# A change to a kernel

A Trainium2 kernel in raw Bass. Each change is traced through the code before it is run; then its result is given, and at the end why.

## The inputs

From the reference program:

~~~python
D_MODEL = 1024
BATCH = 1
SEQ = 512
DEPTH = 2
GRID_W = 64
CTX_LEN = 256
E_CONV = 768
CONV_WIDTH = 31
E_FOURIER = 512
FOURIER_GROUPS = 4
E_REC = 768
REC_HEADS = 6
REC_KEY = E_REC // REC_HEADS
REC_VAL = E_REC // REC_HEADS
CHUNK = 32
N_BRANCH = 3
EPS = 1e-6
K_MAX = 1.0 - 1e-6
_SPLIT_SIZES = (E_CONV, E_CONV, E_CONV,
                E_FOURIER, E_FOURIER,
                E_REC, E_REC, E_REC, E_REC, E_REC,
                N_BRANCH * D_MODEL)
D_IN = 3 * E_CONV + 2 * E_FOURIER + 5 * E_REC + N_BRANCH * D_MODEL
kernel_name = "hybrid_conv_fourier_hgrn2_dit_block"
_drawn_inputs = setup_inputs
def setup_inputs(seed: int = 0) -> dict:
    key = jax.random.key(seed)
    ks = jax.random.split(key, 24)
    def nrm(k, shape, scale):
        return jax.random.normal(k, shape, jnp.float32) * scale
    return {
        "x": nrm(ks[0], (BATCH, SEQ, D_MODEL), 1.0),
        "c": nrm(ks[1], (BATCH, D_MODEL), 1.0),
        "ctx": nrm(ks[2], (BATCH, CTX_LEN, D_MODEL), 1.0),
        "c_ctx": nrm(ks[3], (D_MODEL,), 1.0),
        "w_ada": nrm(ks[4], (DEPTH, D_MODEL, 3 * D_MODEL), 0.5 * D_MODEL ** -0.5),
        "b_ada": nrm(ks[5], (DEPTH, 3 * D_MODEL), 0.02),
        "norm_g": 1.0 + nrm(ks[6], (DEPTH, D_MODEL), 0.02),
        "w_in": nrm(ks[7], (DEPTH, D_MODEL, D_IN), D_MODEL ** -0.5),
        "conv_w": nrm(ks[8], (DEPTH, CONV_WIDTH, 1, E_CONV), CONV_WIDTH ** -0.5),
        "conv_b": nrm(ks[9], (DEPTH, E_CONV), 0.02),
        "conv_ln_g": 1.0 + nrm(ks[10], (DEPTH, E_CONV), 0.02),
        "conv_ln_b": nrm(ks[11], (DEPTH, E_CONV), 0.02),
        "rec_lb": nrm(ks[12], (2, DEPTH, E_REC), 0.5),
        "rec_norm_g": 1.0 + nrm(ks[13], (DEPTH, E_REC), 0.02),
        "w_pa": nrm(ks[14], (DEPTH, E_CONV, D_MODEL), E_CONV ** -0.5),
        "w_pb": nrm(ks[15], (DEPTH, E_FOURIER, D_MODEL), E_FOURIER ** -0.5),
        "w_pc": nrm(ks[16], (DEPTH, E_REC, D_MODEL), E_REC ** -0.5),
        "w_out": nrm(ks[17], (DEPTH, D_MODEL, D_MODEL), D_MODEL ** -0.5),
        "final_g": 1.0 + nrm(ks[18], (D_MODEL,), 0.02),
    }
def setup_inputs(seed=0):
    import zlib
    import numpy as np
    out = dict(_drawn_inputs(seed))
    spreads = {}
    factors = {'ctx': 8.0,
     'c_ctx': 8.0,
     'b_ada': 3.797,
     'norm_g': 7.487,
     'conv_b': 8.0,
     'conv_ln_g': 21.452,
     'conv_ln_b': 23.277,
     'rec_lb': 2.737,
     'rec_norm_g': 8.0,
     'final_g': 8.497}
    for name, (base, spread) in spreads.items():
        noise = np.random.default_rng([zlib.crc32(name.encode()), seed]).standard_normal(out[name].shape)
        drawn = base * np.exp(spread * noise) if base else spread * noise
        out[name] = __import__('jax').numpy.asarray(drawn.astype(out[name].dtype))
    for name, factor in factors.items():
        out[name] = (out[name] * factor).astype(out[name].dtype)
    return out
~~~

## The kernel

This version passes the check below. Parts that the changes do not touch are left out, as marked.

~~~python
from contextlib import ExitStack
import numpy as np
import concourse.bass as bass
from concourse import mybir
P = 128
D_MODEL = 1024
DEPTH = 2
NX = 512
NCTX = 256
T_ALL = NX + NCTX
GRID_W = 64
E_CONV = 768
E_FOURIER = 512
E_REC = 768
TAPS = 31
PAD = TAPS // 2
EPS = 1e-6
K_MAX = 1.0 - 1e-6
KD = D_MODEL // P
JC = E_CONV // P
GF = E_FOURIER // P
HR = E_REC // P
CHUNK = 128
SUB = 32
LEVELS = [0, 1, 2, 4, 8, 16, 32, 64]
NLEV = len(LEVELS)
# ... lines 27 to 32 stand in the diff
ALU = mybir.AluOpType
ACT = mybir.ActivationFunctionType
VPL = 242
V_NORM, V_BADA, V_CW, V_CB, V_LG, V_LB, V_RG = 0, 8, 32, 218, 224, 230, 236
V_RLB = DEPTH * VPL
# ... lines 38 to 40 left out
D_XC, D_XS = 0, 4 * NX
D_CC, D_CS = 8 * NX, 8 * NX + 2 * NCTX
D_CH = 8 * NX + 4 * NCTX
NPOS = KD // 2 * (NX // GRID_W + GRID_W)
NDFT = D_CH + 2 * P
K_ID, K_SEL, K_MSK, K_ASEL = 0, P, 7 * P, 7 * P + SUB
NCONST = 7 * P + SUB + 4
N_B, N_PB, N_R, N_CZ, N_C, N_PC, N_PA, N_O = 2 * GF, 2 * KD, 4 * HR, HR, 5 * JC, 2 * (KD - JC), 2 * KD, KD
U_B = 0
U_PB = U_B + N_B
U_R = U_PB + N_PB
U_CZ = U_R + N_R
U_C = U_CZ + N_CZ
U_PC = U_C + N_C
U_PA = U_PC + N_PC
U_O = U_PA + N_PA
N_UNITS = U_O + N_O
KB, KC_, KA = E_FOURIER // P, E_REC // P, E_CONV // P
def build(nc, x_in, pos_in, vec_in, const_in, mask_in, dft_in, w_b, w_r, w_cz, w_c, w_g, w_pa, w_pb, w_pc, w_o, w_ada, out):
    ctx = ExitStack()
    with ctx:
        def sb(name, shape, dt=F32):
            return ctx.enter_context(nc.sbuf_tensor(name, shape, dt))
        def sem(name):
            return ctx.enter_context(nc.semaphore(name))
        hh = sb("hh", [P, KD, T_ALL], F32R)
        hl = sb("hl", [P, KD, T_ALL], F32R)
        raw = sb("raw", [P, 2, 1024])
        whi = sb("whi", [P, 2, 1024], F32R)
        wlo = sb("wlo", [P, 2, 1024], F32R)
        vec = sb("vec", [P, NVEC])
        const = sb("const", [P, NCONST])
        masks = sb("masks", [P, NMASK, SUB], I32)
        onecol = sb("onecol", [P, 64])
        cstat = sb("cstat", [P, KD, 32])
        ctmp = sb("ctmp", [P, 2 * KD])
        adat = sb("adat", [P, 24, 2])
        coef = sb("coef", [P, KD, 2])
# ... lines 79 to 87 stand in the diff
        ctx.enter_context(nc.sbuf_tensor("work_area", [P, WORK_KB * 256 + 8], F32))
        def at(name, kb, shape, dt=F32):
            t = nc.alloc_sbuf_tensor_at(name, shape, dt, offset=w0 + int(kb * 1024))
            assert int(kb * 1024) + int(np.prod(shape[1:])) * 4 <= WORK_KB * 1024, name
            return t
        y = at("y", 0, [P, KD, T_ALL])
        pos = at("pos", 0, [P, NPOS])
        sq_h = at("sq_h", 16, [P, 2, T_ALL])
        dft_raw = at("dft_raw", 0, [P, NDFT])
# ... lines 97 to 100 left out
        dch = at("dch", 48, [P, NDFT], F32R)
        dcl = at("dcl", 69, [P, NDFT], F32R)
# ... lines 103 to 105 left out
        ht = at("ht", 88, [P, 2, T_ALL])
# ... lines 107 to 133 left out
        ach = at("ach", 24, [P, JC, T_ALL], F32R)
        acl = at("acl", 42, [P, JC, T_ALL], F32R)
# ... lines 136 to 153 left out
        outb = at("outb", 48, [P, KD, NX])
# ... lines 155 to 157 left out
        aux = ctx.enter_context(nc.psum_tensor("aux", [P, 2048], F32))
        x_keep = nc.dram_tensor("x_keep", [P, KD, T_ALL], F32, kind="Internal").ap()
        raw_full = [sem("raw_full0"), sem("raw_full1")]
        vec_in_s, const_s, mask_s, x_s, pos_s, dft_s = [sem(n) for n in ("vec_loaded", "const_loaded", "masks_loaded", "x_loaded", "pos_loaded", "dft_loaded")]
# ... lines 162 to 166 left out
        x_ready, h_ready = sem("x_ready"), sem("h_ready")
        ada_mm, ada_rowed, ada_tmm, ada_t = sem("ada_rows_multiplied"), sem("ada_rows_out"), sem("ada_columns_multiplied"), sem("ada_ready")
        sq_ready, sq_used = sem("squares_ready"), sem("squares_summed")
        stat_mm, stat_v, stat_s, stat_r = sem("mean_summed"), sem("variance_ready"), sem("root_ready"), sem("scale_ready")
        bc_mm, bc_used = sem("scale_spread"), sem("spread_used")
        ht_ready, hf_ready = sem("normed_ready"), sem("operand_hi_ready")
        dft_h, dft_ready = sem("dft_rounded"), sem("dft_split")
# ... lines 174 to 193 left out
            def add(self, ins, s=None, v=None):
                if s is None:
                    self.n += 1
                    s, v = self.s, self.base + self.n
                self.signals.append((s, v))
                return ins.then_inc(s, 1)
# ... lines 200 to 205 left out
        def tokens(l):
            return T_ALL if l == 0 else NX
        def halves(t):
            return [(0, NX), (NX, T_ALL)] if t == T_ALL else [(0, NX)]
        def segs(t):
            return [(0, 0, NX), (1, NX, T_ALL)] if t == T_ALL else [(0, 0, NX)]
        def half0(l, u):
            return (l * N_UNITS + u) // 2
        class Unit:
            def __init__(self, half, k=0):
                self.half, self.slot = half + k // 2, k % 2
                self.n = self.half * 2 + self.slot
# ... lines 218 to 221 left out
        BCN = [1, 6, 1, 1, 1, 6, 1, 1, 1]
        sq0 = [sum(SQN[:i]) for i in range(10)]
        bc0 = [sum(BCN[:i]) for i in range(10)]
        def fresh(i):
# ... lines 226 to 233 stand in the diff
            def load(u, src, first=False):
                n = src.shape[-1]
                if not first:
                    wait(sp, split, u.n - 1)
# ... lines 238 to 245 left out
            for l in range(DEPTH):
# ... lines 247 to 249 left out
                with sp.Fori(1 if l == 0 else 0, GF) as g:
                    for k in range(2):
                        load(Unit(half0(l, U_B) + g, k), w_b[l, g * 2 + k])
# ... lines 253 to 267 left out
                for d in range(JC, KD):
                    load(Unit(half0(l, U_PC) + d - JC, 0), w_g[l, 2, d])
                    load(Unit(half0(l, U_PC) + d - JC, 1), w_pc[l, d])
                with sp.Fori(0, KD) as d:
                    load(Unit(half0(l, U_PA) + d, 0), w_g[l, 0, d])
                    load(Unit(half0(l, U_PA) + d, 1), w_pa[l, d])
                def next_ada(kc):
                    for b in range(2):
                        sp.dma_start(ada_w[b][:, :, kc, :], w_ada[1, b, :, :, kc, :]).then_inc(ada_full[b], 16)
                for k in range(2):
# ... lines 278 to 291 stand in the diff
        def _(pool):
            def split_unit(u, n=1024):
                s = u.slot
                wait(pool, raw_full[s], u.half * 16 + 16)
                wait(pool, unit_mm, u.n - 1)
                pool.sem_inc(passed["pool"], 1)
                nc.gpsimd.tensor_scalar(whi[:, s, 0:n], raw[:, s, 0:n], 1.0, 0.0, ALU.mult, ALU.add).then_inc(rounded, 1)
                wait(pool, rounded, u.n + 1)
                nc.gpsimd.tensor_tensor(wlo[:, s, 0:n], raw[:, s, 0:n], whi[:, s, 0:n].bitcast(F32), ALU.subtract).then_inc(split, 1)
            for l in range(DEPTH):
# ... lines 302 to 304 left out
                with pool.Fori(1 if l == 0 else 0, GF) as g:
                    for k in range(2):
                        split_unit(Unit(half0(l, U_B) + g, k))
# ... lines 308 to 313 left out
                with pool.Fori(0, JC // 2) as m:
                    for s in range(2):
                        for k in range(4):
                            split_unit(Unit(half0(l, U_C) + m * 5, 5 * s + k))
                        split_unit(Unit(half0(l, U_C) + m * 5, 5 * s + 4), KC_ * P)
                with pool.Fori(0, KD - JC) as d:
                    split_unit(Unit(half0(l, U_PC) + d, 0))
                    split_unit(Unit(half0(l, U_PC) + d, 1), KC_ * P)
                split_unit(Unit(half0(l, U_PA), 0))
                split_unit(Unit(half0(l, U_PA), 1), KA * P)
                for k in range(JC):
                    pool.wait_ge(ac_h, (2 * l + 1) * HR + k + 1)
                    t = tokens(l)
                    nc.gpsimd.tensor_tensor(acl[:, k, 0:t], tm[:, k % 2, 0:t], ach[:, k, 0:t].bitcast(F32), ALU.subtract).then_inc(ca_l, 1)
                with pool.Fori(1, KD) as d:
                    split_unit(Unit(half0(l, U_PA) + d, 0))
                    split_unit(Unit(half0(l, U_PA) + d, 1), KA * P)
# ... lines 331 to 334 left out
        def _(pe):
            def begin(u):
                wait(pe, split, u.n + 1)
                wait(pe, unit_out, u.n - 1)
            def streamed_unit(u, t, nk=KD, rh=hh, rl=hl):
                wait(pe, rounded, u.n + 1)
                wait(pe, unit_out, u.n - 1)
                for last, pairs in ((False, ((whi, rh), (whi, rl))), (True, ((wlo, rh),))):
                    if last:
                        wait(pe, split, u.n + 1)
                    for kc in range(nk):
                        for n, (a, b) in enumerate(pairs):
                            for (c0, c1) in halves(t):
                                ins = nc.tensor.matmul(ps[u.slot][:, c0:c1], a[:, u.slot, kc * P:(kc + 1) * P], b[:, kc, c0:c1],
                                                       start=(kc == 0 and n == 0 and not last), stop=(last and kc == nk - 1))
                ins.then_inc(unit_mm, 1)
            def part(u, t, kcs, nk=KD, rh=hh, rl=hl, ready=None):
                ins = None
                for kc in kcs:
                    if ready is not None:
                        wait(pe, ready[0], ready[1] + kc + 1)
                    for n, (a, b) in enumerate(((whi, rh), (whi, rl), (wlo, rh))):
                        for (c0, c1) in halves(t):
                            ins = nc.tensor.matmul(ps[u.slot][:, c0:c1], a[:, u.slot, kc * P:(kc + 1) * P], b[:, kc, c0:c1],
                                                   start=(kc == 0 and n == 0), stop=(kc == nk - 1 and n == 2))
                if nk - 1 in kcs:
                    ins.then_inc(unit_mm, 1)
            def unit(u, t, nk=KD, rh=hh, rl=hl, ready=None):
                begin(u)
                part(u, t, range(nk), nk, rh, rl, ready)
            def ada(l, b):
# ... lines 366 to 371 left out
                for k4 in range(KD // 2):
                    for q in range(4):
                        kc = (q % 2) * (KD // 2) + k4
                        ins = nc.tensor.matmul(aux[32 * q:32 * q + 32, 1536:2048], cstat[:, kc, :], ada_w[b][:, q // 2, kc, :],
                                               start=(k4 == 0), stop=(k4 == KD // 2 - 1))
                ins.then_inc(ada_mm, 1)
                pe.wait_ge(ada_rowed, n + 1)
                pe.wait_ge(const_s, 16)
                for b4 in range(4):
                    ins = nc.tensor.matmul(aux[:, 1536 + 4 * b4:1540 + 4 * b4], ada_row[:, b4 * P:(b4 + 1) * P], asel, start=True, stop=True)
# ... lines 382 to 388 stand in the diff
            def sums(i, tiles, w, src, ready, col_of=lambda k: 0, squares=True):
                wait(pe, bc_used, bc0[i])
                for k in range(tiles):
                    ins = sum_tile(k, tiles, w, src(k), ready, col_of(k))
                    if squares:
                        ins.then_inc(sq_used, 1)
                if not squares:
                    ins.then_inc(stat_mm, 1)
# ... lines 397 to 416 stand in the diff
                wait(pe, unit_out, Unit(half0(l, U_B) + g, 0).n + 1)
                wait(pe, bulo, G + 1)
                wait(pe, abt, G)
                pe.wait_ge(dft_ready, l + 1)
                for c in range(chunks(l)):
                    for n, (a, b) in enumerate(((buh, dch), (buh, dcl), (bul, dch))):
                        ins = nc.tensor.matmul(aux[:, 256 * c:256 * c + 256], a[:, c * P:(c + 1) * P], b[:, D_CH:D_CH + 2 * P], start=(n == 0), stop=(n == 2))
                ins.then_inc(dft1_mm, 1)
            def dft2(l, g):
                G = l * GF + g
                wait(pe, alo_s, G + 1)
                for (o, n, first, cnt, dc, ds) in ((1024, NX, 0, 4, D_XC, D_XS), (1536, NCTX, 4, 2, D_CC, D_CS)):
# ... lines 429 to 431 left out
                    for (c, p, q) in steps:
                        a = (ahi, ahi, alo)[q]
                        b = (dch, dcl, dch)[q]
                        b0 = (dc, ds)[p] + c * n
                        a0 = (first + c) * 256 + p * P
                        ins = nc.tensor.matmul(aux[:, o:o + n], a[:, a0:a0 + P], b[:, b0:b0 + n],
                                               start=((c, p, q) == steps[0]), stop=((c, p, q) == steps[-1]))
                ins.then_inc(dft2_mm, 1)
            def recurrence(l, h, us):
# ... lines 441 to 444 left out
                def level(n):
# ... lines 446 to 459 left out
                    for c in range(nch):
                        if m < 64:
                            for q in range(4):
                                tb = c * CHUNK + q * SUB
                                dst = aux[32 * q:32 * q + 32, o + c * SUB:o + (c + 1) * SUB]
# ... lines 465 to 474 left out
                        else:
                            c0 = c * CHUNK
                            nc.tensor.matmul(aux[0:64, o + c * 64:o + (c + 1) * 64], kk[:, 0, c0:c0 + 64], qq[:, 0, c0 + 64:c0 + 128], start=True, stop=True)
                            ins = nc.tensor.matmul(aux[64:128, o + c * 64:o + (c + 1) * 64], kk[:, 1, c0 + 64:c0 + 128], qq[:, 1, c0:c0 + 64], start=True, stop=True)
                    ins.then_inc(lvl_mm, 1)
                todo = [(u, tt, kc) for (u, tt) in us for kc in range(KD)]
                def fill(n):
                    for _ in range(min(n, len(todo))):
                        u, tt, kc = todo.pop(0)
                        if kc == 0:
                            begin(u)
                        part(u, tt, [kc])
# ... lines 487 to 489 left out
                for c in range(6):
                    ins = nc.tensor.transpose(aux[:, A + c * P:A + (c + 1) * P], stv[:, c * P:(c + 1) * P], ident)
# ... lines 492 to 499 left out
                for d, order, o in ((0, FWD, B), (1, BWD, A)):
# ... lines 501 to 505 left out
                    for n, c in enumerate(order):
                        ins = nc.tensor.transpose(aux[:, o + n * P:o + (n + 1) * P], kk[:, d, c * P:(c + 1) * P], ident)
                    ins.then_inc(k_tr, 1)
                fill(3)
                for d, order, o in ((0, FWD, B), (1, BWD, A)):
                    wait(pe, kt_s, 2 * H + 1 + d)
                    for n, c in enumerate(order):
                        ins = nc.tensor.matmul(aux[:, o + n * P:o + (n + 1) * P], kt[:, d, n, :], vt[:, c, :], start=True, stop=True)
# ... lines 514 to 517 left out
                for c in range(nch):
# ... lines 519 to 523 left out
                    for n, (a, b) in enumerate(terms):
                        ins = nc.tensor.matmul(aux[:, B + c * P:B + (c + 1) * P], a, b, start=(n == 0), stop=(n == len(terms) - 1))
                ins.then_inc(o_mm, 1)
                fill(len(todo))
            def merge(l, hb, nk, rh, rl):
                t = tokens(l)
                streamed_unit(Unit(hb, 0), t)
                streamed_unit(Unit(hb, 1), t, nk, rh, rl)
            for l in range(DEPTH):
                t = tokens(l)
# ... lines 534 to 544 stand in the diff
                for kc in range(KD):
                    for u in first:
                        part(u, t, [kc], ready=(h_ready, l * KD))
# ... lines 548 to 555 stand in the diff
                    dft2(l, g - 1)
                    unit(Unit(half0(l, U_B) + g, 1), t)
                    dft1(l, g)
                streamed_unit(Unit(half0(l, U_PB), 0), t)
                dft2(l, GF - 1)
# ... lines 561 to 572 left out
                sums(i0 + 1, HR, w, lambda k: sq_r[:, k % 2, :], (sq_ready, sq0[i0 + 1]), col_of=lambda k: k)
                u5 = Unit(half0(l, U_CZ), 5)
                begin(u5)
                part(u5, t, range(0, KD - HR))
                for r in range(HR):
                    spread_rows(i0 + 1, r, w, stc, (stat_r, fresh(i0 + 1) + 1))
                    part(u5, t, [KD - HR + r])
                with pe.Fori(0, JC // 2) as m:
                    for s in range(2):
                        for k in range(4):
                            streamed_unit(Unit(half0(l, U_C) + m * 5, 5 * s + k), t)
                        pe.wait_ge(ac_l, (l + 1) * HR)
                        streamed_unit(Unit(half0(l, U_C) + m * 5, 5 * s + 4), t, KC_, ach, acl)
# ... lines 586 to 608 stand in the diff
                with pe.Fori(1, KD // 2 - 1) as d:
                    for k in range(2):
                        streamed_unit(Unit(half0(l, U_O) + d, k), t)
                    x_sums(i, w, (d - 1) * 2)
                if l == 0:
                    ada(1, 0)
                    ada(1, 1)
                for k in range(2):
                    streamed_unit(Unit(half0(l, U_O) + KD // 2 - 1, k), t)
# ... lines 618 to 624 stand in the diff
        @block.scalar
        def _(act):
            own = Done(act, act_done)
            def take(u, *ops):
                wait(act, unit_mm, u.n + 1)
# ... lines 630 to 633 left out
            def copy_to(dst, src, f=ACT.Copy, **kw):
# ... lines 635 to 637 left out
            def ada(l, b):
# ... lines 639 to 641 left out
                nc.scalar.activation(ada_row[:, :], aux[:, 1536:2048], ACT.Copy).then_inc(ada_rowed, 1)
            def squares(i, tiles, w4, dst, src, ready=None):
                for k in range(tiles):
                    if ready is not None:
                        wait(act, ready[0], ready[1] + k + 1)
                    wait(act, sq_used, sq0[i] + k - 1)
# ... lines 648 to 654 stand in the diff
                    u = Unit(hb, k)
                    wait(act, p_done, s)
                    take(u, copy_to(dst[:, 0:t], ps[u.slot][:, 0:t], f))
            def operand(n0, k, t, dst_h):
                act.wait_ge(tm_s, n0 + k + 1)
                nc.scalar.activation(dst_h[:, k, 0:t], (t1 if (n0 // HR) % 2 == 0 else tm)[:, k % 2, 0:t], ACT.Copy).then_inc(ac_h, 1)
# ... lines 661 to 663 left out
            own.all_but()
            nc.scalar.activation(ctmp[:, :], vec[:, V_CC:V_CC + 2 * KD], ACT.Sigmoid).then_inc(c_ready, 1)
            for l in range(DEPTH):
                t = tokens(l)
# ... lines 668 to 674 stand in the diff
                act.wait_ge(sq_used, sq0[i0 + 1])
                act.wait_ge(ada_t, 3 * l + 2)
                act.dma_start(dft_raw[:, :], dft_in).then_inc(dft_s, 16)
                act.wait_ge(x_ready, (l + 1) * KD)
                act.dma_start(x_keep, x[:, :, :]).then_inc(x_kept, 16)
                for k in range(KD):
                    act.wait_ge(ht_ready, l * KD + k + 1)
# ... lines 682 to 692 stand in the diff
                    wait(act, dft1_mm, l * GF + g)
                    take(u, copy_to(bur[:, 0:t], ps[u.slot][:, 0:t]), copy_to(buh[:, 0:t], ps[u.slot][:, 0:t]))
                def take_bz(g):
                    u = Unit(half0(l, U_B) + g, 1)
                    wait(act, abt, l * GF + g)
                    take(u, copy_to(bz[:, 0:t], ps[u.slot][:, 0:t], ACT.Silu))
                def take_dft1(g):
# ... lines 700 to 704 left out
                    nc.scalar.activation(ar[:, 0:n], aux[:, 0:n], ACT.Copy)
                    nc.scalar.activation(ahi[:, 0:n], aux[:, 0:n], ACT.Copy).then_inc(a_out, 1)
                def round_fourier(g):
# ... lines 708 to 710 left out
                    nc.scalar.activation(abh[:, g, 0:t], bt[:, 0:t], ACT.Copy).then_inc(abh_s, 1)
# ... lines 712 to 742 left out
                def take_vt(h):
# ... lines 744 to 746 left out
                    nc.scalar.activation(vt[:, :, :].rearrange("p c v -> p (c v)"), aux[:, 0:T_ALL], ACT.Copy).then_inc(vt_s, 1)
                def mix(h, n):
# ... lines 749 to 755 left out
                    nc.scalar.activation(km[:, n % 2, 0:t], rows(kk, 0, [2 * m, t // (2 * m)], [T_ALL + m, 2], [1, m]), ACT.Copy).then_inc(km_s, 1)
                def take_kt(h):
                    H = h + l * HR
                    for d, o in ((0, 1024), (1, 0)):
                        wait(act, k_tr, 2 * H + d + 1)
                        wait(act, ds_mm, 2 * H)
                        nc.scalar.activation(kt[:, d, :, :].rearrange("p c v -> p (c v)"), aux[:, o:o + 5 * P], ACT.Copy).then_inc(kt_s, 1)
                def take_o(h):
# ... lines 764 to 767 left out
                    nc.scalar.activation(ot[:, h, 0:t], aux[:, 1024:1024 + t], ACT.Copy).then_inc(o_out, 1)
# ... lines 769 to 791 left out
                squares(i0 + 1, HR, t, sq_r, lambda k: ot[:, k, 0:t])
                take_cz(4)
                root(i0 + 1, t // 4)
                take_cz(5)
                for k in range(HR):
                    operand(2 * l * HR, k, t, ach)
                s8 = 24 * l + 8
                with act.Fori(0, JC // 2) as m:
                    for s in range(2):
                        def uu(k):
                            return Unit(half0(l, U_C) + m * 5, 5 * s + k)
                        for k, (dst, f) in enumerate(((sg, ACT.Sigmoid), (av, ACT.Copy))):
# ... lines 804 to 809 left out
                        for k, (dst, f) in ((3, (gst, ACT.Sigmoid)), (4, (pst, ACT.Copy))):
                            wait(act, p_done, m * 2 + (s + s8))
                            take(uu(k), copy_to(dst[:, 0:t], ps[uu(k).slot][:, 0:t], f))
                merge(l, half0(l, U_PC), s8 + JC, gst, pst)
                squares(i0 + 3, JC, t, sq_l, lambda k: cu[:, k, 0:t], ready=(xc_s, l * JC))
                u = Unit(half0(l, U_PC) + 1, 0)
                act.wait_ge(p_done, s8 + JC + 1)
                take(u, copy_to(gst[:, 0:t], ps[0][:, 0:t], ACT.Sigmoid))
                root(i0 + 3, t // 4)
                u = Unit(half0(l, U_PC) + 1, 1)
                take(u, copy_to(pst[:, 0:t], ps[1][:, 0:t]))
                for k in range(JC + 1):
# ... lines 822 to 826 left out
                    if k > 0:
                        operand((2 * l + 1) * HR, k - 1, t, ach)
                s16 = 24 * l + 16
                merge(l, half0(l, U_PA), s16, gst, pst)
                act.wait_ge(ca_l, (l + 1) * JC)
                def gate_ada(kc):
                    act.dma_start(ada_w[2][:, :, kc, :], w_ada[l, 2, :, :, kc, :]).then_inc(ada_full[2], 16)
                gate_ada(0)
                with act.Fori(1, KD) as d:
                    gate_ada(d)
                    merge(l, half0(l, U_PA) + d, d + s16, gst, pst)
                act.dma_start(x[:, :, :], x_keep).then_inc(x_back, 16)
                for k in range(KD):
                    act.wait_ge(p_done, s16 + 8)
                    nc.scalar.activation(hh[:, k, 0:t], y[:, k, 0:t], ACT.Copy).then_inc(hf_ready, 1)
# ... lines 842 to 844 left out
                def take_o_unit(hb, k, dv):
# ... lines 846 to 850 left out
                    for (i, c0, c1) in segs(t):
                        ins = nc.scalar.activation(oxs[:, k, c0:c1], ps[u.slot][:, c0:c1], ACT.Copy, scale=adat[:, 16 + dv, i:i + 1])
                    ins.then_inc(unit_out, 1)
                def square(k, dv):
                    wait(act, x_ready, KD * (l + 1) + dv + 1)
                    wait(act, sq_used, sq0[i0 + 4] + dv - 1)
                    if not isinstance(dv, int):
                        held()
                    nc.scalar.activation(sq_h[:, k, 0:t], x[:, dv, 0:t], ACT.Square).then_inc(sq_ready, 1)
# ... lines 860 to 874 left out
            root(8, NX // 4)
# ... lines 876 to 880 left out
        def _(dve):
            own = Done(dve, dve_done)
            add = own.add
            tt, ts, stt = nc.vector.tensor_tensor, nc.vector.tensor_scalar, nc.vector.scalar_tensor_tensor
# ... lines 885 to 891 left out
            def ada(l, b):
                n = 3 * l + b
                dve.wait_ge(ada_tmm, n + 1)
                ins = tt(rows(adat, 16 * b, [8, 2], [2, 4], [1, 2]), rows(aux, 1536, [2, 2], [4, 4], [1, 2]),
# ... lines 896 to 898 left out
                else:
                    add(ins)
                    own.all_but()
                    add(ts(coef[:, :, :], adat[:, 8:16, :], 1.0, None, ALU.add))
                    own.all_but()
                    add(tt(coef[:, :, :], coef[:, :, :], rows(vec, l * VPL + V_NORM, [1, KD], [0, 2]), ALU.mult), ada_t, n + 1)
            def variance(i, w, count, eps, root=True):
                if root:
# ... lines 907 to 916 stand in the diff
                if first:
                    add(tt(y[:, d, 0:t], g_[:, 0:t], p_[:, 0:t], ALU.mult), p_done, None)
                else:
                    add(tt(p_[:, 0:t], g_[:, 0:t], p_[:, 0:t], ALU.mult))
# ... lines 921 to 936 left out
            add(tt(rows(cstat, 0, [32, KD], [1, 2]), rows(ctmp, 0, [2, KD], [1, 2]), rows(vec, V_CC, [2, KD], [1, 2]), ALU.mult), lb_r)
            add(tt(lbw[:, 3, :], lbw[:, 1, :], lbw[:, 2, :], ALU.add))
            own.all_but()
            add(nc.vector.reciprocal(lbw[:, 4, :], lbw[:, 3, :]))
            own.all_but()
            add(tt(lbw[:, 5, :], lbw[:, 1, :], lbw[:, 4, :], ALU.mult))
            add(tt(lbw[:, 6, :], lbw[:, 2, :], lbw[:, 4, :], ALU.mult))
# ... lines 944 to 949 left out
            for l in range(DEPTH):
                add(ts(oml[:, l, :, :], l2(7 - l), -1.0, 1.0, ALU.mult, ALU.add))
            dve.wait_ge(x_s, 16)
            dve.wait_ge(pos_s, 16)
            for k in range(KD):
                nr = NX // GRID_W
                p_ap = rows(pos, k * nr, [1, nr], [0, GRID_W]) if k < KD // 2 else rows(pos, KD // 2 * nr + (k - KD // 2) * GRID_W, [0, nr], [1, GRID_W])
                xk = x[:, k, 0:NX].rearrange("p (r c) -> p r c", c=GRID_W)
                add(tt(xk, xk, p_ap, ALU.add), x_ready)
            for l in range(DEPTH):
# ... lines 960 to 979 stand in the diff
                        for (i, c0, c1) in segs(T_ALL):
                            ins = stt(hl[:, k - 1, c0:c1], ht[:, (k - 1) % 2, c0:c1], adat[:, k - 1, i:i + 1], hh[:, k - 1, c0:c1].bitcast(F32), ALU.add, ALU.subtract)
                        add(ins, h_ready, l * KD + k)
                w = t // 4
                own.all_but()
                dve.sem_inc(bc_used, 1)
                for n in range(4):
                    a, b = NDFT * n // 4, NDFT * (n + 1) // 4
                    dve.wait_ge(dft_h, 4 * l + n + 1)
                    ins = tt(dcl[:, a:b], dft_raw[:, a:b], dch[:, a:b].bitcast(F32), ALU.subtract)
                    if n == 3:
                        add(ins, dft_ready, l + 1)
                def split_bu(g):
                    wait(dve, unit_out, Unit(half0(l, U_B) + g, 0).n + 1)
                    wait(dve, dft1_mm, l * GF + g)
                    add(tt(bul[:, 0:t], bur[:, 0:t], buh[:, 0:t].bitcast(F32), ALU.subtract), bulo)
                def gate_fourier(g):
# ... lines 997 to 1000 left out
                    add(tt(bt[:, 0:t], aux[:, 1024:1024 + t], bz[:, 0:t], ALU.mult), abt)
# ... lines 1002 to 1019 left out
                def head(h, hb_v):
# ... lines 1021 to 1023 left out
                    for d in range(2):
                        add(ts(kk[:, d, :], sig[:, d, :], oml[:, l, d, bass.ds(h, 1)] if not isinstance(h, int) else oml[:, l, d, h:h + 1],
                               K_MAX, ALU.mult, ALU.min))
                    own.all_but()
                    add(ts(ff[:, :, :], kk[:, :, :], -1.0, 1.0, ALU.mult, ALU.add))
# ... lines 1029 to 1032 left out
                    add(tt(qq[:, :, 0:t], rows(stq, 0, [0, 2], [1, t]), ff[:, :, 0:t], ALU.mult), q_ready, H * NLEV + 1)
                    def place(n):
# ... lines 1035 to 1037 left out
                        if m < 32:
                            src = aux[:, o:o + nch * SUB].rearrange("p (c t) -> p c t", t=SUB)
# ... lines 1040 to 1043 left out
                            if m == 0:
                                add(tt(dst, src, rows(const, K_MSK, [0, nch], [1, SUB]), ALU.mult), lvl_used, H * (NLEV - 1) + n + 1)
# ... lines 1046 to 1048 left out
                            if m == 16:
                                own.all_but()
                                for q in range(4):
                                    add(ts(sc[32 * q:32 * q + 32, 0:nch, 32 * q:32 * q + 32],
                                           near[32 * q:32 * q + 32, 0:nch * SUB].rearrange("p (c t) -> p c t", t=SUB), 1.0, None, ALU.mult))
                        elif m == 32:
                            for q in range(4):
                                r = q ^ 1
                                ins = ts(sc[32 * q:32 * q + 32, 0:nch, 32 * r:32 * r + 32],
                                         aux[32 * q:32 * q + 32, o:o + nch * SUB].rearrange("p (c t) -> p c t", t=SUB), 1.0, None, ALU.mult)
                            add(ins, lvl_used, H * (NLEV - 1) + n + 1)
                        else:
                            for q in range(2):
                                r = 1 - q
                                ins = ts(sc[64 * q:64 * q + 64, 0:nch, 64 * r:64 * r + 64],
                                         aux[64 * q:64 * q + 64, o:o + nch * 64].rearrange("p (c t) -> p c t", t=64), 1.0, None, ALU.mult)
                            add(ins, sc_s, H + 1)
                    def widen(n):
# ... lines 1067 to 1071 left out
                        add(tt(k_ap, k_ap, rows(src, 1, [nb - 1, 2], [2, nb // 2], [0, m]), ALU.mult), k_ready, H * NLEV + n + 1)
                        add(tt(q_ap, q_ap, rows(src, 0, [nb + 1, 2], [2, t // (2 * m)], [0, m]), ALU.mult), q_ready, H * NLEV + n + 1)
                        add(tt(tl[2 * m][:, :, :], rows(src, 0, [nb, 2], [2, nb // 2]), rows(src, 1, [nb, 2], [2, nb // 2]), ALU.mult))
# ... lines 1075 to 1080 left out
                    for n in range(5):
                        for d, order, o in ((0, FWD, 1024), (1, BWD, 0)):
                            if n == 0:
                                wait(dve, ds_mm, 2 * H + d + 1)
                                add(ts(st[:, d, 0, :], aux[:, o:o + P], 1.0, None, ALU.mult))
                            else:
                                own.all_but(1)
                                c = order[n]
                                ins = stt(st[:, d, n, :], st[:, d, n - 1, :], tl[128][:, d, c:c + 1], aux[:, o + n * P:o + (n + 1) * P], ALU.mult, ALU.add)
# ... lines 1090 to 1095 left out
                variance(i0 + 1, w, P, EPS)
                for k in range(HR):
                    dve.wait_ge(bc_mm, bc0[i0 + 1] + k + 1)
                    v = quarters(ot[:, k, 0:t], w)
                    add(tt(v, v, spread(w), ALU.mult), bc_used, bc0[i0 + 1] + k + 1)
                for k in range(HR + 1):
                    if k < HR:
                        dve.wait_ge(unit_out, Unit(half0(l, U_CZ), k).n + 1)
                        wait(dve, bc_used, bc0[i0 + 1] + k + 1)
                        wait(dve, ac_h, 2 * l * HR + k - 1)
                        wait(dve, ac_l, l * HR + k - 1)
                        add(stt(t1[:, k % 2, 0:t], ot[:, k, 0:t], vec[:, l * VPL + V_RG + k:l * VPL + V_RG + k + 1], cz[:, k, 0:t], ALU.mult, ALU.mult), tm_s)
                    if k > 0:
                        dve.wait_ge(ac_h, 2 * l * HR + k)
                        add(tt(acl[:, k - 1, 0:t], t1[:, (k - 1) % 2, 0:t], ach[:, k - 1, 0:t].bitcast(F32), ALU.subtract), ac_l)
# ... lines 1111 to 1114 left out
                def conv(m):
                    for s in range(2):
# ... lines 1117 to 1120 left out
                        for (i, c0, c1) in segs(t):
                            o = PAD + (2 * PAD if i else 0)
                            ins = tt(ub[:, o + c0:o + c1], sg[:, c0:c1], av[:, c0:c1], ALU.mult)
                        ins.then_inc(u_done, 1)
                        add(ts(wj[:, 0:31], vec[:, bass.ds(m * (2 * TAPS) + (l * VPL + V_CW + s * TAPS), TAPS)], 1.0, None, ALU.mult))
                        own.all_but()
                        add(ts(acca[:, 0:W], ub[:, 0:W], wj[:, 0:1], vec[:, bass.ds(m * 2 + (l * VPL + V_CB + s), 1)], ALU.mult, ALU.add))
                        add(ts(accb[:, 0:W], ub[:, 1:1 + W], wj[:, 1:2], None, ALU.mult))
                        for k in range(2, TAPS):
                            acc = acca if k % 2 == 0 else accb
                            own.all_but(1)
                            add(stt(acc[:, 0:W], ub[:, k:k + W], wj[:, k:k + 1], acc[:, 0:W], ALU.mult, ALU.add))
                        own.all_but()
                        for (i, c0, c1) in segs(t):
                            o = 2 * PAD if i else 0
                            ins = tt(cu[:, j, c0:c1], acca[:, o + c0:o + c1], accb[:, o + c0:o + c1], ALU.add)
                        ins.then_inc(conv_done, 1)
                        wait(dve, unit_out, Unit(hb, 5 * s + 4).n + 1)
                        add(tt(pst[:, 0:t], gst[:, 0:t], pst[:, 0:t], ALU.mult))
                        own.all_but()
                        add(tt(y[:, j, 0:t], y[:, j, 0:t], pst[:, 0:t], ALU.add), p_done, None)
                ns = len(segs(t))
                loop(0, JC // 2, 2 * (1 + TAPS + 1), conv)
                s8 = 24 * l + 8
                merge(l, half0(l, U_PC), JC, s8 + JC, gst, pst)
                variance(i0 + 2, w, E_CONV, 0.0, root=False)
                dve.wait_ge(bc_mm, bc0[i0 + 2] + 1)
                for k in range(JC):
                    v = quarters(cu[:, k, 0:t], w)
                    add(tt(v, v, spread(w), ALU.subtract), xc_s, l * JC + k + 1)
                own.all_but()
                dve.sem_inc(bc_used, 1)
                variance(i0 + 3, w, E_CONV, EPS)
                dve.wait_ge(bc_mm, bc0[i0 + 3] + 1)
                for k in range(JC + 2):
                    if k < JC:
                        v = quarters(cu[:, k, 0:t], w)
                        add(tt(v, v, spread(w), ALU.mult), lnt_s, l * JC + k + 1)
# ... lines 1159 to 1161 left out
                    if k > 1:
# ... lines 1163 to 1166 left out
                        add(tt(tm[:, j % 2, 0:t], lu[:, j % 2, 0:t], az[:, j, 0:t], ALU.mult), tm_s)
                merge(l, half0(l, U_PC) + 1, JC + 1, s8 + JC + 1, gst, pst)
                s16 = 24 * l + 16
                loop(0, KD, 1, lambda d: merge(l, half0(l, U_PA) + d, d, d + s16, gst, pst))
                for k in range(KD):
                    dve.wait_ge(hf_ready, (2 * l + 1) * KD + k + 1)
                    add(tt(hl[:, k, 0:t], y[:, k, 0:t], hh[:, k, 0:t].bitcast(F32), ALU.subtract), y_ready)
# ... lines 1174 to 1186 left out
            variance(8, NX // 4, D_MODEL, EPS)
# ... lines 1188 to 1271 left out
~~~

## The check

Each version is built for the chip and then run in the instruction-level simulator with its race detector on. The run must end, and the outputs must be finite and agree with the reference within bounds. A version can fail by a data race, a semaphore race, a deadlock, NaN or inf, wrong values, a read of memory that it has not written, or a refusal by the build. The simulator fills memory that was never written with NaN and refuses most reads of bytes that still belong to an earlier tile.

## Change 1, to the kernel above

~~~diff
--- before.py
+++ after.py
@@ -27,6 +27,7 @@
 NMASK = 6
 NMIX = 5
 ADA_W = 512
+WX = T_ALL // 3
 F32 = mybir.dt.float32
 F32R = mybir.dt.float32r
 I32 = mybir.dt.int32
@@ -79,9 +80,9 @@
         oml = sb("oml", [P, DEPTH, 2, HR])
         lbw = sb("lbw", [P, 8, 12])
         wj = sb("wj", [P, 32])
-        sta = sb("sta", [P, 192])
-        stb = sb("stb", [P, 192])
-        stc = sb("stc", [P, 192])
+        sta = sb("sta", [P, WX])
+        stb = sb("stb", [P, WX])
+        stc = sb("stc", [P, WX])
         WORK_KB = 122
         w0 = nc.sbuf_base
         w0 = (w0 + 31) // 32 * 32
@@ -226,8 +227,10 @@
             return sum(1 for k in range(i) if k not in (2, 6))
         def quarters(ap2, w):
             return ap2.rearrange("p (j w) -> p j w", w=w)
+        def runs(w):
+            return 3 if w == WX else 4
         def spread(w):
-            return aux[:, :].rearrange("p (b c) -> p b c", b=4)[:, :, 0:w]
+            return aux[:, :].rearrange("p (b c) -> p b c", b=4)[:, 0:runs(w), 0:w]
         block = ctx.enter_context(nc.Block())
         @block.sync
         def _(sp):
@@ -278,14 +281,12 @@
                     load(Unit(half0(l, U_O), k), w_o[l, k])
                 if l == 0:
                     sp.wait_ge(ada_rowed, 3)
-                    for kc in range(KD // 2):
-                        next_ada(kc)
                 with sp.Fori(1, KD // 2 - 1) as d:
                     for k in range(2):
                         load(Unit(half0(l, U_O) + d, k), w_o[l, d * 2 + k])
                     if l == 0:
-                        for kc in range(2):
-                            next_ada(d * 2 + (KD // 2 - 2 + kc))
+                        for kc in range(KD // 2):
+                            next_ada(d * (KD // 2) + (kc - KD // 2))
                 for k in range(2):
                     load(Unit(half0(l, U_O) + KD // 2 - 1, k), w_o[l, KD - 2 + k])
         @block.gpsimd
@@ -382,7 +383,7 @@
                 ins.then_inc(ada_tmm, 1)
             def sum_tile(k, tiles, w, src, ready, c=0):
                 wait(pe, ready[0], ready[1] + k + 1)
-                for j in range(4):
+                for j in range(runs(w)):
                     ins = nc.tensor.matmul(aux[32 * j:32 * j + 32, 0:w], onecol[:, 32 - c:64 - c], src[:, j * w:(j + 1) * w],
                                            start=(k == 0), stop=(k == tiles - 1))
                 return ins
@@ -397,20 +398,20 @@
             def spread_rows(i, r, w, src, ready):
                 wait(pe, ready[0], ready[1])
                 wait(pe, bc_used, bc0[i] + r)
-                for j in range(4):
+                for j in range(runs(w)):
                     ins = nc.tensor.matmul(aux[:, 512 * j:512 * j + w], const[32 * j:32 * j + 32, K_SEL + r * P:K_SEL + (r + 1) * P],
                                            src[32 * j:32 * j + 32, 0:w], start=True, stop=True)
                 ins.then_inc(bc_mm, 1)
             def x_sums(i, w, first, n=2, stop=False):
                 wait(pe, sq_ready, first + sq0[i] + n)
                 for k in range(n):
-                    for j in range(4):
+                    for j in range(runs(w)):
                         ins = nc.tensor.matmul(aux[32 * j:32 * j + 32, 0:w], onecol[:, 32:64], sq_h[:, k % 2, j * w:(j + 1) * w],
                                                start=False, stop=stop and k == n - 1)
                     ins.then_inc(sq_used, 1)
             def clear_sums(i, w):
                 wait(pe, bc_used, bc0[i])
-                for j in range(4):
+                for j in range(runs(w)):
                     nc.tensor.matmul(aux[32 * j:32 * j + 32, 0:w], onecol[:, 0:32], const[:, 0:w], start=True, stop=False)
             def dft1(l, g):
                 G = l * GF + g
@@ -534,11 +535,11 @@
                 i0 = 4 * l
                 if l == 0:
                     pe.wait_ge(setup, 1)
-                    sums(0, KD, T_ALL // 4, lambda k: sq_h[:, k % 2, :], (sq_ready, 0))
+                    sums(0, KD, WX, lambda k: sq_h[:, k % 2, :], (sq_ready, 0))
                     ada(0, 0)
                     ada(0, 1)
                 wait(pe, ada_t, 3 * l + 2)
-                spread_rows(i0, 0, T_ALL // 4, stc, (stat_r, fresh(i0) + 1))
+                spread_rows(i0, 0, WX, stc, (stat_r, fresh(i0) + 1))
                 first = [Unit(half0(l, U_B), k) for k in range(2)]
                 for u in first:
                     begin(u)
@@ -548,8 +549,11 @@
                 streamed_unit(Unit(half0(l, U_B) + 1, 0), t)
                 wait(pe, bc_used, bc0[i0] + 1)
                 dft1(l, 0)
-                streamed_unit(Unit(half0(l, U_B) + 1, 1), t)
+                u = Unit(half0(l, U_B) + 1, 1)
+                begin(u)
+                part(u, t, range(0, KD // 2))
                 dft2(l, 0)
+                part(u, t, range(KD // 2, KD))
                 dft1(l, 1)
                 with pe.Fori(2, GF) as g:
                     unit(Unit(half0(l, U_B) + g, 0), t)
@@ -586,23 +590,30 @@
                 merge(l, half0(l, U_PC), KC_, ach, acl)
                 sums(i0 + 2, JC, w, lambda k: cu[:, k, :], (conv_done, l * JC), squares=False)
                 spread_rows(i0 + 2, 0, w, sta, (stat_v, i0 + 3))
-                u = Unit(half0(l, U_PC) + 1, 0)
-                begin(u)
-                part(u, t, [0])
+                todo = []
+                for u, n, hi_, lo_ in ((Unit(half0(l, U_PC) + 1, 0), KD, hh, hl), (Unit(half0(l, U_PC) + 1, 1), KC_, ach, acl),
+                                       (Unit(half0(l, U_PA), 0), KD, hh, hl)):
+                    todo += [(u, kc, n, hi_, lo_) for kc in range(n)]
+                def next_parts(n):
+                    for _ in range(min(n, len(todo))):
+                        u, kc, nk, hi_, lo_ = todo.pop(0)
+                        if kc == 0:
+                            begin(u)
+                        part(u, t, [kc], nk, hi_, lo_)
+                next_parts(JC)
                 wait(pe, bc_used, bc0[i0 + 2] + 1)
                 for k in range(JC):
-                    part(u, t, [k + 1])
                     sum_tile(k, JC, w, sq_l[:, k % 2, :], (sq_ready, sq0[i0 + 3])).then_inc(sq_used, 1)
-                part(u, t, range(JC + 1, KD))
-                streamed_unit(Unit(half0(l, U_PC) + 1, 1), t, KC_, ach, acl)
+                    next_parts(1)
+                next_parts(4)
                 spread_rows(i0 + 3, 0, w, stc, (stat_r, fresh(i0 + 3) + 1))
-                streamed_unit(Unit(half0(l, U_PA), 0), t)
+                next_parts(len(todo))
                 unit(Unit(half0(l, U_PA), 1), t, KA, ach, acl, ready=(ca_l, l * JC))
                 with pe.Fori(1, KD) as d:
                     merge(l, half0(l, U_PA) + d, KA, ach, acl)
                 wait(pe, bc_used, bc0[i0 + 4])
                 ada(l, 2)
-                i, w = i0 + 4, t // 4
+                i, w = i0 + 4, WX if l == 0 else NX // 4
                 unit(Unit(half0(l, U_O), 0), t, ready=(y_ready, l * KD))
                 unit(Unit(half0(l, U_O), 1), t)
                 clear_sums(i, w)
@@ -618,7 +629,7 @@
                 x_sums(i, w, KD - 4)
                 x_sums(i, w, KD - 2, n=1)
                 wait(pe, sq_ready, sq0[i] + KD)
-                for j in range(4):
+                for j in range(runs(w)):
                     ins = nc.tensor.matmul(aux[32 * j:32 * j + 32, 0:w], onecol[:, 32:64], sq_h[:, 1, j * w:(j + 1) * w], start=False, stop=True)
                 ins.then_inc(sq_used, 1)
             spread_rows(8, 0, NX // 4, stc, (stat_r, fresh(8) + 1))
@@ -648,7 +659,8 @@
                     nc.scalar.activation(dst[:, k % 2, 0:w4], src(k), ACT.Square).then_inc(sq_ready, 1)
             def root(i, w):
                 act.wait_ge(stat_v, i + 1)
-                nc.scalar.activation(stb[:, 0:w], sta[:, 0:w], ACT.Sqrt).then_inc(stat_s, 1)
+                n = 32 * runs(w)
+                nc.scalar.activation(stb[0:n, 0:w], sta[0:n, 0:w], ACT.Sqrt).then_inc(stat_s, 1)
             def merge(l, hb, s, g_, p_):
                 t = tokens(l)
                 for k, (dst, f) in enumerate(((g_, ACT.Sigmoid), (p_, ACT.Copy))):
@@ -668,7 +680,7 @@
                 i0 = 4 * l
                 if l == 0:
                     squares(0, KD, T_ALL, sq_h, lambda k: x[:, k, :], ready=(x_ready, 0))
-                root(i0, 192)
+                root(i0, WX)
                 if l == 0:
                     for b in range(2):
                         ada(0, b)
@@ -682,11 +694,12 @@
                     for (i, c0, c1) in segs(T_ALL):
                         ins = nc.scalar.activation(hh[:, k, c0:c1], ht[:, k % 2, c0:c1], ACT.Identity, bias=adat[:, k, i:i + 1])
                     ins.then_inc(hf_ready, 1)
-                act.wait_ge(dft_s, 16 * (l + 1))
-                act.wait_ge(h_ready, (l + 1) * KD)
-                for n in range(4):
-                    a, b = NDFT * n // 4, NDFT * (n + 1) // 4
-                    nc.scalar.activation(dch[:, a:b], dft_raw[:, a:b], ACT.Copy).then_inc(dft_h, 1)
+                    if k == KD - 4:
+                        act.wait_ge(dft_s, 16 * (l + 1))
+                    if k >= KD - 4:
+                        n = k - (KD - 4)
+                        a, b = NDFT * n // 4, NDFT * (n + 1) // 4
+                        nc.scalar.activation(dch[:, a:b], dft_raw[:, a:b], ACT.Copy).then_inc(dft_h, 1)
                 def take_bu(g):
                     u = Unit(half0(l, U_B) + g, 0)
                     wait(act, bulo, l * GF + g)
@@ -907,10 +920,11 @@
                     dve.wait_ge(sq_used, sq0[i + 1])
                 else:
                     dve.wait_ge(stat_mm, i // 4 + 1)
-                add(ts(sta[:, 0:w], aux[:, 0:w], 1.0 / count, eps, ALU.mult, ALU.add), stat_v, i + 1)
+                n = 32 * runs(w)
+                add(ts(sta[0:n, 0:w], aux[0:n, 0:w], 1.0 / count, eps, ALU.mult, ALU.add), stat_v, i + 1)
                 if root:
                     dve.wait_ge(stat_s, fresh(i) + 1)
-                    add(nc.vector.reciprocal(stc[:, 0:w], stb[:, 0:w]), stat_r, fresh(i) + 1)
+                    add(nc.vector.reciprocal(stc[0:n, 0:w], stb[0:n, 0:w]), stat_r, fresh(i) + 1)
             def merge(l, hb, d, s, g_, p_, first=False):
                 t = tokens(l)
                 wait(dve, unit_out, Unit(hb, 1).n + 1)
@@ -960,20 +974,18 @@
                 t = tokens(l)
                 i0 = 4 * l
                 w = t // 4
-                variance(i0, 192, D_MODEL, EPS)
+                variance(i0, WX, D_MODEL, EPS)
                 if l == 0:
                     for b in range(2):
                         ada(0, b)
                 dve.wait_ge(bc_mm, bc0[i0] + 1)
-                w = T_ALL // 4
+                w = WX
                 for k in range(KD + 1):
                     if k < KD:
                         wait(dve, h_ready, l * KD + k - 1)
-                        for (i, c0, c1, b) in ((0, 0, 2 * w, 0), (0, 2 * w, NX, 2), (1, NX, 3 * w, 2), (1, 3 * w, T_ALL, 3)):
-                            ww = min(w, c1 - c0)
-                            o = c0 - b * w if c1 - c0 < w else 0
-                            ins = stt(quarters(ht[:, k % 2, c0:c1], ww), quarters(x[:, k, c0:c1], ww), coef[:, k, i:i + 1],
-                                      spread(w)[:, b:b + (c1 - c0) // ww, o:o + ww], ALU.mult, ALU.mult)
+                        for (i, c0, c1) in segs(T_ALL):
+                            ins = stt(quarters(ht[:, k % 2, c0:c1], w), quarters(x[:, k, c0:c1], w), coef[:, k, i:i + 1],
+                                      spread(w)[:, c0 // w:c1 // w, :], ALU.mult, ALU.mult)
                         add(ins, ht_ready)
                     if k > 0:
                         dve.wait_ge(hf_ready, l * 2 * KD + k)
~~~

### Trace

1. Hunks in order.
- `WX = T_ALL // 3` = 256.
- `sta`, `stb`, `stc` grow from 192 to 256 columns, 768 bytes per partition in all.
- `runs(w)` is 3 for 256, else 4. `spread` takes `runs(w)` banks of `aux`.
- Sync: all eight `next_ada` calls now stand in the `d` loop (`ada_w[b]`, `ada_full[b]`).
- PE: `sum_tile`, `spread_rows`, `x_sums`, `clear_sums` and the last sum loop over `runs(w)`. Statistics 0 and 4 use WX.
- PE: unit (B+1, 1) is cut in two around `dft2(l, 0)`.
- PE: the three units around statistic `i0 + 3` go through a `todo` list.
- ACT and DVE: `root` and `variance` work on `32 * runs(w)` partitions.
- ACT: rounding `dft_raw` into `dch` moves into the norm loop; the wait on `h_ready` goes.
- DVE: the norm uses two `stt` per tile instead of four.

2. Space. hh, hl: 49152. raw, whi, wlo: 24576. work_area: 31240*4 = 124960. const: 932*4 = 3728. masks 768, onecol 256, cstat 1024, ctmp 64, adat 192, coef 64, oml 96, lbw 384, wj 128. The three statistics: 3072. Without vec this is 208464. The definition of NVEC is left out; 484 columns plus rec_lb (24), two c vectors (16) and final_g (8) suggest 532, or 2128 bytes: 210592. The Trainium skill's SBUF page gives about 208 KiB usable, 212992 bytes. About 2400 bytes remain.

3. Does every width meet the right run count? The widths are 256 (i = 0 and 4), 192 (layer 0's others) and 128 (layer 1's others and i = 8). Only 256 gives 3 runs. `i, w = i0 + 4, WX if l == 0 else NX // 4` gives 256 for i = 4, read by `variance(i0, WX, ...)` and `root(i0, WX)` at l = 1. It gives 128 for i = 8, read by `variance(8, NX // 4, ...)`. DVE restores `w = t // 4` after the norm. The PE assignment of `w` before `sums(i0 + 1, HR, w, ...)` is left out, but the earlier program needed one there: no `w` existed at l = 0, and 192 had to become 128 at l = 1.

4. Unwritten rows? For i = 0, `sum_tile` writes `aux[0:96, 0:256]` from source columns 0:256, 256:512, 512:768. `sta[0:96]`, `stb[0:96]`, `stc[0:96]` follow. `spread_rows` reads rows 32j..32j+31 for j = 0, 1, 2 only, so rows 96:128 are not touched. Statistics at 192 and 128 columns write all 128 rows first. Column 255 is inside the enlarged tensors. Closed.

5. Is the spread aligned with the tokens? `spread_rows` writes `aux` columns 0:256, 512:768, 1024:1280, each within one bank. `segs(T_ALL)` gives (0, 512) and (512, 768). The first `stt` has `ht` and `x` as [P, 2, 256] against `spread(w)[:, 0:2, :]`; the second [P, 1, 256] against `[:, 2:3, :]`. Only one input lies in PSUM. The segment boundary falls exactly on a run boundary, and coef index i follows the segment. The values are right.

6. Accumulation in `x_sums` at l = 0: `clear_sums` opens quadrants 0 to 2 of bank 0 with `start=True`, 256 columns, using zeros times `const[:, 0:256]` (932 columns exist). Later matmuls have `start=False`. Between them `ada(1, b)` writes columns 1536 to 2048, bank 3. The skill's PSUM page says a first matmul clears bits only in its own bank and quadrants, so bank 0's sums survive. Units write `ps`, another tensor. Dropping j = 3 simply leaves quadrant 3 of bank 0 and bank 3 unused.

7. `next_ada`: `Fori(1, 3)` runs d = 1, 2. Index d*4 + (kc − 4) gives 0..3, then 4..7. All eight slices once, per b, as before. `sp.wait_ge(ada_rowed, 3)` still precedes them. Could PE's `ada(1, 0)` wait on a DMA held behind a load that needs `ada(1, 0)`? The last DMAs stand after the loads for d = 2, whose `wait(sp, split, u.n - 1)` needs only the unit two before. Those units come before `ada(1, 0)` on PE. The last units' loads come after the DMAs. No cycle; a later issue cannot expose an earlier reader either.

8. Cutting (B+1, 1): `part(u, t, range(0, 4))` opens `ps[1]` and does not signal, since 7 is not in the range. `dft2(l, 0)` waits `alo_s`. Can the producer of `alo_s` need this unit's `unit_mm`, which now comes after? The ACT call order is left out. But `take_bz(1)` has `wait(act, abt, l * GF + g)` = one past the layer's start, met by `gate_fourier(0)`, which consumes `dft2(l, 0)`. Hence in the passing order `take_dft1(0)` already had to precede `take_bz(1)`, and no DVE work before alo could await this unit's `unit_out`. Pool's split of the next unit needs only unit (B+1, 0). The second half then adds kc 4..7, stops at n = 2 and increments once. No cycle.

9. The `todo` list: A = (PC+1, 0) 8 parts, B = (PC+1, 1) 6, C = (PA, 0) 8. `next_parts(6)` does A0..A5. In the sum loop one part follows each sum: A6, A7, B0, B1, B2, B3. `next_parts(4)` does B4, B5, C0, C1. Then the spread, then C2..C7.
B's `begin` needs (PC, 0) evacuated, which ACT's `merge` does before its squares. C's `begin` needs `unit_out` for A. On ACT, `take` of A stands after the six squares and before `root(i0 + 3, ...)`. Square k waits `sq_used` at k − 1, and all six sums precede C0 on PE. Pool splits C after A7's `unit_mm`. So C0 starts without `stat_r`, and the spread follows.

10. Is `ach` or `acl` overwritten under B? ACT's `operand((2 * l + 1) * HR, ...)` comes after `take` of B, which waits B's `unit_mm`; Pool's `acl` waits `ac_h`. C reads only hh and hl. Slot 0 of whi is rewritten after A's `unit_mm`, `ps[0]` after A's evacuation. Closed.

11. Early rounding into `dch` (48 to 69 KB). Who uses those bytes while the norm still runs? `ht` is at 88 to 94, `dft_raw` 0 to 21, hh and hl outside. The place of `x` is left out. Could `x` overlap? `act.dma_start(x_keep, x[:, :, :])` is not awaited by `x_kept` before the old `dch` writes either; an overlap would race there, and the earlier version passes, so none exists. At k = 4 ACT has waited `ht_ready` for k = 4, which follows DVE's ada and `bc_mm`; older readers are behind that.

12. The removed `h_ready` wait also guarded later ACT writes over `ht`. `take_bu(0)` waits `unit_mm` of (B, 0), and `part(..., ready=(h_ready, l * KD))` makes PE wait for h_ready through kc = 7. The guard is transitive. `dcl` overlaps `ht` at 88 to 90, but DVE writes it after the norm loop and `own.all_but()`, when ACT's `ht` reads are covered by the last `hf_ready` wait.

13. `dft_h` still rises four per layer, in slice order, after `act.wait_ge(dft_s, ...)` at k = 4. That DMA is issued earlier on ACT and depends on nothing later, so DVE's waits at 4*l + n + 1 are met.

14. Weighing: no fault is found. The riskiest new access is the early `dch` write, closed by the address ranges and the `ht_ready` wait; the `unit_mm` chain through `h_ready` closes the later ACT writes over `ht`. Residual doubt rests on left-out layout and the thin space margin. The forecast is a pass.

Verdict before the run: it passes the check (chance of passing: 87 in 100).

### Result

The version passed the check.

## Why change 1 passed

A near version read memory that it had not written, or went out of bounds:

~~~text
RuntimeError: Attempt to read data for psum tensor aux (id: 3) accessed memory that's partially uninitialized
~~~

From that version to this one:

~~~diff
--- before.py
+++ after.py
@@ -660,5 +660,6 @@
             def root(i, w):
                 act.wait_ge(stat_v, i + 1)
-                nc.scalar.activation(stb[:, 0:w], sta[:, 0:w], ACT.Sqrt).then_inc(stat_s, 1)
+                n = 32 * runs(w)
+                nc.scalar.activation(stb[0:n, 0:w], sta[0:n, 0:w], ACT.Sqrt).then_inc(stat_s, 1)
             def merge(l, hb, s, g_, p_):
                 t = tokens(l)
@@ -920,8 +921,9 @@
                 else:
                     dve.wait_ge(stat_mm, i // 4 + 1)
-                add(ts(sta[:, 0:w], aux[:, 0:w], 1.0 / count, eps, ALU.mult, ALU.add), stat_v, i + 1)
+                n = 32 * runs(w)
+                add(ts(sta[0:n, 0:w], aux[0:n, 0:w], 1.0 / count, eps, ALU.mult, ALU.add), stat_v, i + 1)
                 if root:
                     dve.wait_ge(stat_s, fresh(i) + 1)
-                    add(nc.vector.reciprocal(stc[:, 0:w], stb[:, 0:w]), stat_r, fresh(i) + 1)
+                    add(nc.vector.reciprocal(stc[0:n, 0:w], stb[0:n, 0:w]), stat_r, fresh(i) + 1)
             def merge(l, hb, d, s, g_, p_, first=False):
                 t = tokens(l)
~~~

Statistic 0 is the first printed use of `aux`. With `WX` = 256, `runs(w)` gives 3, so `sum_tile` writes rows 0 to 95 of columns 0 to 255, and nothing printed has written rows 96 to 127 before. `n = 32 * runs(w)` cuts `variance` and `root` to 96 rows. `spread_rows` then reads `stc` rows 0 to 95 only, so no unwritten row is touched. At 192 and 128 columns there are 4 runs and all 128 rows are summed.

The near version kept `aux[:, 0:w]` in `variance`. Its message names a partially uninitialized read of `aux`; the message does not name the instruction, but the `variance` read for statistic 0 is the likely one, since only that differing line reads `aux`. The whole-height `sta` and `stb` reads would have handled rows nobody uses, but with the `aux` read cut they too would have read unwritten rows, so they had to be cut as well.

The deciding rule is the checker's refusal to read unwritten memory, stated with the check and shown by the message. The results in rows 0 to 95 would be the same either way, so on a chip the extra rows would likely be harmless (not run).

The early `dch` rounding at 48 to 69 KB misses `ht` (88 to 94) and `dft_raw` (0 to 21); the place of `x`, which the norm still reads, is not printed, and there the passing run is the evidence.

The trace in hindsight. The forecast was right. Step 4 decided it: it matched rows 0 to 95 through sum, variance, root and spread, exactly where the near version failed.

Step 9 is imprecise in "B's `begin` needs (PC, 0) evacuated": B is (PC+1, 1), and `wait(pe, unit_out, u.n - 1)` reaches back two units, to (PC, 1). ACT's `merge` evacuates that one before its squares too, so the conclusion stands.

Step 2 guessed NVEC as 532; the build settles that the space suffices. Step 8 rested on an ACT call order partly left out, and steps 11 and 12 on unprinted layout; the simulator run shows neither a cycle nor a race.

To carry over. When a reduction is repacked into fewer 32-row groups, check that every later read of the accumulator and its derived tiles is cut to the rows actually written, above all at first use.
